# A change to a kernel

A Trainium2 kernel in raw Bass. Each change is traced through the code before it is run; then its result is given, and at the end why.

## The inputs

From the reference program:

~~~python
D_MODEL = 1024
BATCH = 1
SEQ = 512
DEPTH = 1
HEAD_DIM = 64
MIX_WIDTH = D_MODEL
ATTN_WIDTH = MIX_WIDTH // 2
ATTN_Q_HEADS = ATTN_WIDTH // HEAD_DIM
ATTN_KV_HEADS = 2
KV_WIDTH = ATTN_KV_HEADS * HEAD_DIM
WINDOW = 128
ATTN_BLOCK = 128
RWKV_WIDTH = MIX_WIDTH // 4
RWKV_HEADS = RWKV_WIDTH // HEAD_DIM
DECAY_LORA = 64
ICLR_LORA = 64
RWKV_LN_EPS = 64e-5
GLA_VAL_WIDTH = MIX_WIDTH // 4
GLA_HEADS = 4
GLA_VAL_DIM = GLA_VAL_WIDTH // GLA_HEADS
GLA_KEY_WIDTH = GLA_VAL_WIDTH // 2
GLA_KEY_DIM = GLA_KEY_WIDTH // GLA_HEADS
GLA_GATE_LORA = 16
GLA_GATE_NORMALIZER = 16.0
GLA_CHUNK = 64
IN_SPLITS = (ATTN_WIDTH, KV_WIDTH, KV_WIDTH, ATTN_WIDTH,
             3 * RWKV_WIDTH, RWKV_WIDTH,
             GLA_KEY_WIDTH, GLA_KEY_WIDTH, GLA_VAL_WIDTH, GLA_VAL_WIDTH)
IN_WIDTH = 2 * ATTN_WIDTH + 2 * KV_WIDTH + 4 * RWKV_WIDTH + 2 * GLA_KEY_WIDTH + 2 * GLA_VAL_WIDTH
NORM_EPS = 1e-6
DEPTH_2 = 2
N_META = 16
BLOCK_Q = 128
ROPE_THETA = 10000.0
RMS_EPS = 1e-6
def setup_inputs(seed=0):
    out = dict(first_inputs(seed))
    for name, value in second_inputs(seed + 1).items():
        if name != "x":
            out[name + "_2"] = value
    return out
def setup_inputs(seed=0):
    import zlib
    import numpy as np
    out = dict(_drawn_inputs(seed))
    spreads = {}
    factors = {'attn_sinks': 4.357,
     'rwkv_mu_w': 8.0,
     'rwkv_a0': 4.001,
     'rwkv_k_k': 5.165,
     'rwkv_k_a': 2.887,
     'rwkv_ln_w': 3.394,
     'rwkv_ln_b': 4.687,
     'gla_gk_b': 3.448,
     'gla_norm_w': 3.373,
     'da_lambda_q1_2': 8.0,
     'da_subln_2': 3.265,
     'dsa_norm_2': 4.327,
     'dsa_idx_k_norm_2': 5.623,
     'ffn_norm_2': 2.877,
     'ffn_conv_b_2': 2.923}
    for name, (base, spread) in spreads.items():
        noise = np.random.default_rng([zlib.crc32(name.encode()), seed]).standard_normal(out[name].shape)
        drawn = base * np.exp(spread * noise) if base else spread * noise
        out[name] = __import__('jax').numpy.asarray(drawn.astype(out[name].dtype))
    for name, factor in factors.items():
        out[name] = (out[name] * factor).astype(out[name].dtype)
    return out
~~~

## The kernel

This version passes the check below. Parts that the changes do not touch are left out, as marked.

~~~python
import math
from contextlib import ExitStack
import numpy as np
from concourse import mybir
P = 128
D = 1024
KT = D // P
T1 = 512
META = 16
T2 = T1 + META
HALF = T2 // 2
KEEP = META - 4
# ... lines 13 to 55 left out
def build(nc, ins, out_t):
# ... lines 57 to 61 left out
    AX = mybir.AxisListType
# ... lines 63 to 67 left out
    class Steps:
        def __init__(self, eng, counter):
            self.eng, self.counter, self.n = eng, counter, 0
        def did(self, ins):
            ins.then_inc(self.counter, 1)
            self.n += 1
            return ins
        def settle(self):
            self.eng.wait_ge(self.counter, self.n)
        def link(self, ins):
            self.did(ins)
            self.settle()
    psum = ctx.enter_context(nc.psum_tensor("banks", [P, 8, 512], F32))
# ... lines 81 to 100 left out
    ARENA = 31040
    arena = first.enter_context(nc.sbuf_tensor("arena", [P, ARENA], F32))
# ... lines 103 to 110 left out
        def take(self, *dims):
            n = int(np.prod(dims))
            v = self.base[:, self.at:self.at + n]
            self.at += n
            assert self.at <= self.size, (self.at, self.size)
            names = "abcd"[:len(dims)]
            if len(dims) == 1:
                return v
            return v.rearrange("p (" + " ".join(names) + ") -> p " + " ".join(names), **dict(zip(names[:-1], dims[:-1])))
# ... lines 120 to 175 left out
    cg.at = tail_at - att_at
    g_at = cg.take(4, T1)
    g_es = cg.take(2, T1)
    g_end = att_at - front + cg.at
    g_o = arena[:, front:front + 2 * T1].rearrange("p (j t) -> p j t", j=2)
    cr = Carve(arena[:, front:ARENA], ARENA - front)
# ... lines 182 to 193 stand in the diff
    r_kk = gv
    r_e = r_e_flat.rearrange("p (e i t) -> p e i t", e=3, i=2)
    r_zr = r_e_flat[:, 0:4 * T1].rearrange("p (q m t) -> p m q t", q=2, m=16)
    r_z2 = r_e_flat[:, 4 * T1:6 * T1].rearrange("p (m t) -> p m t", m=16)
    r_z1 = r_zs.rearrange("p i t -> p (i t)").rearrange("p (m t) -> p m t", m=16)
    E_DEC, E_UP, E_DOWN = 0, 1, 2
    agate_flat = agate.rearrange("p k t -> p (k t)")
    r_b = agate_flat[:, 0:2 * T1].rearrange("p (i t) -> p i t", i=2)
    r_bon = agate_flat[:, 2 * T1:4 * T1].rearrange("p (i t) -> p i t", i=2)
    r_dec = sg
# ... lines 204 to 216 stand in the diff
    glamask = first.enter_context(nc.sbuf_tensor("glamask", [P, 7, T1 // 2], U8))
    diagmask = first.enter_context(nc.sbuf_tensor("diagmask", [P, P], U8))
    gblock = first.enter_context(nc.sbuf_tensor("gblock", [P, 256], F32))
    reset64 = first.enter_context(nc.sbuf_tensor("reset64", [P, T1], F32))
# ... lines 221 to 226 left out
        def take(self, name, at, dims):
            if at > self.at:
                rounded.enter_context(nc.sbuf_tensor("ahead_of_" + name, [P, at - self.at], F32))
            self.at = at + int(np.prod(dims))
            return rounded.enter_context(nc.sbuf_tensor(name, [P, *dims], F32R))
# ... lines 232 to 263 left out
    cb.at = ARENA2 - 8 * 2 * T2 - 5 * 1024
# ... lines 265 to 283 left out
    KEYS = slice(META, T2)
    LATER = slice(P, T2)
# ... lines 286 to 313 left out
    names = """once_dve once_pe once_act r_sums r_pointwise r_inputs r_norm_pe r_norm_dve r_norm_act slot_used params_in x_in consts_in meta_in out_stored dve_step act_step
# ... lines 315 to 319 left out
        r_n0 r_nready r_tps r_tsb r_xps x_upd r_wps r_wsb r_wtsb r_mps r_ups r_usb r_kps r_sps r_ssb r_dps r_dsb r_yps r_ysb
# ... lines 321 to 326 left out
    S = {n: sem(n) for n in names}
# ... lines 328 to 373 left out
    def r_bank(i, b):
        return psum[:, 4 * i + b, :]
    def r_out(i, b, c, s, n=64):
        return psum[64 * s:64 * s + 64, 4 * i + b, n * c:n * c + n]
    def items(v, i):
        return v[:, 8 * i:8 * i + 8]
    def eye64(n):
        return rmask[:, 256:320].rearrange("p (a m) -> p a m", a=1).to_broadcast([P, n, 64])
# ... lines 382 to 442 left out
    def unit_blocks(v):
        hd, n = DA_UNITS[v]
        if n == 1:
            return [(0, 0, slice(2 * P, 3 * P)), (1, 1, slice(0, 2 * P))]
        return [(0, n, slice(0, keys(n)))]
    def unit_sums(v, u):
        return 2 * (DA_COLS.index(DA_UNITS[v]) - (DA_UNITS[v][1] == 1) + u)
    def unit_cols(hd):
        first = DA_COLS.index((hd, 0))
        return slice(first, first + 4)
    DSA_UNITS = [(p, n) for p in range(8) for n in range(1, 4)]
    DSA_UNITS[12:12] = [(None, 0), (None, 1)]
    def dsa_maps(v):
        p, n = DSA_UNITS[v]
        if n == 1:
            return [[(2 * j + c, c, b, at) for c in range(2)] for j, (b, at) in enumerate(((1, slice(0, 2 * P)), (0, slice(2 * P, 3 * P))))]
        return [[(c, c, n, slice(0, keys(n)))] for c in range(2)]
# ... lines 460 to 476 left out
    END = (slice(META, META + T1 // 2), slice(META + T1 // 2, T2))
    def tokens(v):
        return slice((0, KEEP, META)[max(0, v - 4)], T2)
# ... lines 480 to 485 left out
    def tensor_block2(pe):
        mm = nc.tensor.matmul
# ... lines 488 to 494 left out
        def both(g, w, x, j, k, first, last, parts=ALL):
# ... lines 496 to 506 left out
        def project(s0, groups, v, free, after=None, parts=ALL, between=None, parts_of=None, pair_of=lambda g: g):
# ... lines 508 to 530 left out
        def dsa_scores(v):
# ... lines 532 to 539 left out
            else:
                for part in dsa_maps(v):
                    for _, c, b, at in part:
                        r = slice(64 * c, 64 * c + 64)
                        last = mm(psum[:, 2 * (v % 2) + c, at], qs[r, p, b * P:(b + 1) * P], kz[r, p, 0:keys(b)], start=True, stop=True)
            last.then_inc(S["a_sc"], 1)
        def dsa_attention():
# ... lines 547 to 559 left out
            def values(v):
# ... lines 561 to 572 left out
                else:
                    for b, at in dsa_blocks(v):
                        o = slice(b * P, (b + 1) * P) if n == 1 else slice(0, P)
# ... lines 576 to 594 left out
        def da_scores(v):
# ... lines 596 to 607 left out
            if hd is None:
                for a in range(2):
                    for par in range(2):
                        for g in range(4):
                            for c in range(2):
                                r = slice(64 * c, 64 * c + 64)
# ... lines 614 to 617 left out
            else:
                for _, b, at in unit_blocks(v):
                    for c in range(2):
                        r = slice(64 * c, 64 * c + 64)
# ... lines 622 to 638 left out
        def da_values_of(v):
# ... lines 640 to 646 left out
            if hd is None:
                pe.wait_ge(S["v_tok"], 9)
                for j, (_, kj) in enumerate(TILES):
                    for g in range(4):
                        r = slice(32 * g, 32 * g + 32)
# ... lines 652 to 821 left out
        def index_weights():
            pe.wait_ge(S["once_dve"], 2)
            for k in range(KT):
                r = slice(32 * (k % 4), 32 * (k % 4) + 32)
# ... lines 826 to 835 left out
        def index_scores(g, k):
# ... lines 837 to 853 left out
            for c in range(2):
                r = slice(64 * c, 64 * c + 64)
# ... lines 856 to 958 left out
    def weight_high(act, n):
        if n >= N_SLOTS:
            return
        if n < S_DA:
            act.wait_ge(S["slot_used"], n - SPLIT + 1 if n >= S_SPLIT + SPLIT else S_IN1)
            act.wait_ge(*ring_loaded(n))
            nc.scalar.activation(ring_hi(n), ring_slot(n), ACT.Copy).then_inc(S["w_hi_done"], 1)
# ... lines 966 to 970 left out
        nc.scalar.activation(split_at(n)[1], split_at(n)[0].bitcast(F32), ACT.Copy, scale=-1.0).then_inc(S["w_negated"], 1)
    def act_block2(act, st):
        A = nc.scalar.activation
# ... lines 974 to 1006 left out
        def to_tokens(j):
            act.wait_ge(S["v_tr"], 9 + j + 1)
            A(vtok[:, 0:4, j * P:(j + 1) * P], psum[:, 6, :].rearrange("p (n m) -> p n m", n=4), ACT.Copy)
            A(vtok[0:16, 4, j * P:(j + 1) * P], psum[0:16, 7, 0:P], ACT.Copy).then_inc(S["v_tok"], 1)
        def output_high(j, base, func=ACT.Copy, **kw):
            act.wait_ge(S["hd_tr"], base + j + 1)
            A(o_hi[:, j, 0:4 * P], turned(j), func, **kw).then_inc(S["o_hi"], 1)
        def last_high(layer, func=ACT.Copy, **kw):
# ... lines 1015 to 1030 left out
        def da_to_tokens(j):
            act.wait_ge(S["v_tr"], j + 1)
            A(vtok[:, 0:4, j * P:(j + 1) * P], psum[:, 4, :].rearrange("p (n m) -> p n m", n=4), ACT.Copy).then_inc(S["v_tok"], 1)
        def da_tails_to_tokens():
            act.wait_ge(S["v_tr"], 9)
            A(vtok[0:16, 4, :].rearrange("p (a m) -> p a m", a=2), psum[0:16, 6:8, :], ACT.Copy).then_inc(S["v_tok"], 1)
        def da_attention():
            def copy(v):
# ... lines 1039 to 1043 left out
                last = A(pt[:, v % 2, 0:w], psum[:, turn_bank(v), 0:w], ACT.Copy)
# ... lines 1045 to 1090 left out
        def dsa_attention():
            def copy(v):
# ... lines 1093 to 1096 left out
                if p is None:
                    A(pt2[:, v % 2, 0, :], psum[:, 4, :], ACT.Copy)
                    A(pt2[0:16, v % 2, 1, 0:P], psum[0:16, 5, 0:P], ACT.Copy).then_inc(S["a_pt"], 1)
                else:
                    w = keys(n) + P * (n == 1)
                    A(pt2[:, v % 2, :, 0:w], psum[:, 4:6, 0:w], ACT.Copy).then_inc(S["a_pt"], 1)
            def high(first, end):
                for p in range(first, end):
                    act.wait_ge(S["a_o"], outputs_done(max(DSA_UNITS.index((p, 3)), LAST_AT[1])))
                    A(o_hi[:, p, :], oT[:, p, :], ACT.Copy).then_inc(S["o_hi"], 1)
# ... lines 1107 to 1114 left out
        def ffn(i, v, s_up):
            t = tokens(v + 1)
            def product_high(m):
                act.wait_ge(S["prod_done"], FT * i + m + 1)
                A(a_hi[:, m, t], u_c[:, (2 * m + 1) % 4, t], ACT.Copy).then_inc(S["a_hi_done"], 1)
# ... lines 1120 to 1165 left out
        st.link(A(k_inv, k_inv, ACT.Ln, bias=eps_col))
        A(k_inv, k_inv, ACT.Exp, scale=-0.5).then_inc(S["once_act"], 1)
# ... lines 1168 to 1207 left out
    def vector_block2(ve, st):
        V = nc.vector
# ... lines 1210 to 1222 left out
        def scale_tables():
            st.did(V.tensor_tensor(cosT, cosT, rs[:, :], ALU.mult))
            st.link(V.tensor_tensor(sinT, sinT, rs[:, :], ALU.mult))
        def tables_times(f):
            st.did(V.tensor_scalar(cosT, cosT, f, None, ALU.mult))
# ... lines 1228 to 1273 left out
        def da_soft(v):
# ... lines 1275 to 1278 left out
            else:
                for u, b, at in unit_blocks(v):
                    last = V.tensor_reduce(stat[:, v % 4, 4 * u:4 * u + 2], psum[:, 2 * (v % 2):2 * (v % 2) + 2, at], AX.X, ALU.min)
# ... lines 1282 to 1294 left out
        def da_attention():
            def out(hd):
                ve.wait_ge(S["a_pv"], DA_UNITS.index((hd, 3 if hd is not None else 4)) + 1)
                o = psum[:, item_bank(hd), :]
                if hd is None:
                    st.link(V.tensor_scalar(otok[:, 4, 0:P], o[:, 0:P], col("parity", 0), None, ALU.mult))
                    V.scalar_tensor_tensor(out=otok[:, 4, 0:P], in0=o[:, P:2 * P], scalar=col("parity", 1), in1=otok[:, 4, 0:P],
                                           op0=ALU.mult, op1=ALU.add).then_inc(S["a_o"], 1)
                else:
                    V.tensor_copy(otok[:, 0:4, hd * P:(hd + 1) * P], o.rearrange("p (n m) -> p n m", n=4)).then_inc(S["a_o"], 1)
            def square_sums(hd):
                ve.wait_ge(S["hd_sq"], DA_ITEMS.index(hd) + 1)
                if hd is None:
                    V.tensor_reduce(osum[:, LAST_COL:LAST_COL + 1], osq[:, 4:5, :], AX.X, ALU.add).then_inc(S["hd_sum"], 1)
                else:
                    V.tensor_reduce(osum[:, unit_cols(hd)], osq[:, 0:4, :], AX.X, ALU.add).then_inc(S["hd_sum"], 1)
            def variance(a, b, items):
                ve.wait_ge(S["hd_sum"], items)
# ... lines 1313 to 1318 left out
            def scale(hd):
# ... lines 1320 to 1324 left out
                V.tensor_tensor(o, o, r.to_broadcast([P, 4, P]), ALU.mult).then_inc(S["hd_done"], 1)
# ... lines 1326 to 1374 left out
        def dsa_attention():
            def normalise(v):
                p, n = DSA_UNITS[v]
                maps = [(0, 0, None, slice(0, T2))] if p is None else [m for part in dsa_maps(v) for m in part]
# ... lines 1379 to 1384 left out
            def out(v):
                p, n = DSA_UNITS[v]
                if p is None:
                    ve.wait_ge(S["a_pv"], values_done(v) - 1)
                    V.tensor_copy(last_rows_sb[:, v % 2, :], psum[:, 6 + v % 2, 0:P]).then_inc(S["a_o"], 1)
                else:
                    first = 0 if n == 1 else n
                    ve.wait_ge(S["a_pv"], values_done(v))
                    V.tensor_copy(oT[:, p, first * P:(n + 1) * P], psum[:, 6 + v % 2, 0:(n + 1 - first) * P]).then_inc(S["a_o"], 1)
            def out_last(v):
# ... lines 1395 to 1397 left out
                for c in range(2):
                    r = slice(64 * c, 64 * c + 64)
# ... lines 1400 to 1424 left out
        def ffn(i, v, s_up, s_down, base, gain=None):
# ... lines 1426 to 1429 left out
            taps = [slice(t.start + j, T2 + j) for j in range(3)]
# ... lines 1431 to 1461 left out
        for g in range(KT + 2):
            if g < KT:
                st.did(V.scalar_tensor_tensor(out=y1(g), in0=y1(g), scalar=small[:, 16 + g:17 + g], in1=rs[:, 0:T1], op0=ALU.mult, op1=ALU.mult))
# ... lines 1465 to 1471 left out
        st.did(V.tensor_scalar(stat2[:, 4:5], stat2[:, 4:5], -LAMBDA_INIT, None, ALU.add))
# ... lines 1473 to 1475 left out
        st.did(V.scalar_tensor_tensor(out=cosT, in0=cosT, scalar=-0.125, in1=rs[:, :], op0=ALU.mult, op1=ALU.mult))
        st.link(V.scalar_tensor_tensor(out=sinT, in0=sinT, scalar=-0.125, in1=rs[:, :], op0=ALU.mult, op1=ALU.mult))
        for i in range(8):
# ... lines 1479 to 1481 left out
            if i == 0:
                V.tensor_tensor(wi_w, wi_w, col("dsa_norm", 0, 8).rearrange("p (k o) -> p k o", o=1).to_broadcast([P, KT, 32]), ALU.mult).then_inc(S["once_dve"], 1)
# ... lines 1484 to 1498 left out
        V.scalar_tensor_tensor(out=k_inv, in0=bank(6), scalar=1.0 / P, in1=k_rs, op0=ALU.mult, op1=ALU.mult).then_inc(S["once_dve"], 1)
        ve.wait_ge(S["once_act"], 3)
        st.did(V.tensor_tensor(k_rs[0:64], cosT[0:64, KEYS], k_inv[0:64], ALU.mult))
# ... lines 1502 to 1514 left out
        def index_sums(u):
# ... lines 1516 to 1526 left out
            if p == 3:
                d = sel[0:w, n - 1, n * P:n * P + w]
                st.did(V.tensor_tensor(d, d, causalf[0:w, 0:w], ALU.add))
# ... lines 1530 to 1543 left out
        for g in range(7, G_V + 1):
            if g % 2:
                i = 10 + (g - 7) // 2
                rope(i, S_DSA, g - 2)
                if i == 16:
                    ve.wait_ge(S["zeroed"], 3)
                    for c in range(2):
                        r = slice(64 * c, 64 * c + 64)
# ... lines 1552 to 1575 left out
        last = KT - 1
# ... lines 1577 to 1593 left out
    def _(sp):
# ... lines 1595 to 1626 left out
        for dst, name in ((bones, "bones"), (causalf[:, :], "causalf"), (rmask[:, :], "rmask"),
# ... lines 1628 to 1634 left out
        def dsa_scatter(i):
            sp.wait_ge(S["rope_done"], i + 1)
            for r in range(4):
                m = 4 * ((i - 8) % 2 if i < 10 else (i - 10) % 4) + r
                dst = (qi_sb if i < 10 else qs if i < 14 else kz)[:, m // 2, :]
                for half, src in enumerate((rope_t(i, 0), rope_t(i, 3))):
                    at = 64 * (m % 2) + 32 * half
                    t = LATER if i < 10 else slice(0, T2)
# ... lines 1643 to 1653 left out
    def _(pe):
        mm = nc.tensor.matmul
# ... lines 1656 to 1673 left out
        for k in range(KT):
            last = mm(psum[:, 6 + k // 4, k % 4 * P:(k % 4 + 1) * P], c_col[:, k:k + 1].to_broadcast([P, P]), ident[:, :], start=True, stop=True)
# ... lines 1676 to 1678 left out
        def ada_quad(q):
            for m in range(4 * q, 4 * q + 4):
                pe.wait_ge(w_loaded[m % RING], 16 * (m // RING + 1))
            for k in range(KT):
                r = slice(32 * (k % 4), 32 * (k % 4) + 32)
# ... lines 1684 to 1697 left out
        def gate_rank(first):
            for k in range(first, first + 4):
                r = slice(32 * (k % 4), 32 * (k % 4) + 32)
# ... lines 1701 to 1754 left out
        def s1_scores(u):
# ... lines 1756 to 1762 left out
            for s in range(2):
                r = slice(64 * s, 64 * s + 64)
# ... lines 1765 to 1777 left out
        def s1_values(u):
# ... lines 1779 to 1785 left out
            for b in range(blocks):
                for s in range(2):
                    r = slice(64 * s, 64 * s + 64)
# ... lines 1789 to 1801 left out
        def spread_columns(out, src):
            for n in range(4):
                for s in range(2):
                    last = mm(out[64 * s:64 * s + 64, n * P:(n + 1) * P], src[:, 2 * n + s:2 * n + s + 1].to_broadcast([P, 64]), ident[:, :],
                              start=True, stop=True)
            return last
        def g_scores(lv):
# ... lines 1809 to 1814 left out
            for c in range(4):
                t = slice(c * P, (c + 1) * P)
                for hd in range(4):
                    r = slice(32 * hd, 32 * hd + 32)
                    if lv < 7:
                        o = slice(c * 64, (c + 1) * 64)
# ... lines 1821 to 1825 left out
        def g_outputs(c):
            if c >= 2:
                pe.wait_ge(S["g_ost"], c - 1)
            t = slice(c * P, (c + 1) * P)
# ... lines 1830 to 1908 left out
        def both_heads(out, lhs, rhs, start=True, stop=True):
            for s in range(2):
                r = slice(64 * s, 64 * s + 64)
                last = mm(out(s), lhs[r], rhs[r], start=start, stop=stop)
            return last
        def products(m):
            o = 256 * (m % 2)
            both_heads(lambda s: psum[64 * s:64 * s + 64, m // 2, o:o + P], r_z1[:, m, :], r_zr[:, m, :, :])
            last = both_heads(lambda s: psum[64 * s:64 * s + 64, m // 2, o + P:o + 2 * P], r_z2[:, m, :], r_zr[:, m, :, :])
# ... lines 1918 to 1928 left out
        def turn(k):
            if k >= 2:
                pe.wait_ge(S["r_toksb"], k - 1)
            else:
                pe.wait_ge(S["r_masked"], 4 * k + 4)
            for m in (2 * TURNS[k], 2 * TURNS[k] + 1):
                at = 64 * (m % 8)
                for q, src in enumerate((r_zr[:, m, 0, :], r_z1[:, m, :], r_z2[:, m, :], zb[:, 4 + m // 8, 1 + at:65 + at])):
# ... lines 1937 to 1942 stand in the diff
            else:
                pe.wait_ge(S["r_nready"], 2 * (lv - 1) + i + 1)
            for c in range(8):
                m = 8 * i + c
                if lv == 1 and c == 0:
# ... lines 1948 to 1966 stand in the diff
            for i in range(2):
                level_t(lv, i)
                if lv < 4:
                    turn(2 * lv + i)
            if lv:
# ... lines 1972 to 1974 left out
        for i in range(2):
            for c in range(8):
                last = both_heads(lambda s: r_out(i, 2, c, s), r_pr[:, 8 * i + c, 2, :], r_tok[:, 8 * i + c, 3, :])
            last.then_inc(S["r_wps"], 1)
        for i in range(2):
# ... lines 1980 to 1996 stand in the diff
                m = 8 * i + c
                last = both_heads(lambda s: r_out(i, 0, c, s), r_wtt[:, m, :], r_tok[:, m, 1, :])
            last.then_inc(S["r_mps"], 1)
        for i in range(2):
            pe.wait_ge(S["r_usb"], i + 1)
            for c in range(7):
                m = 8 * i + c
                both_heads(lambda s: r_out(i, 2, c, s), r_tok[:, m, 1, :], r_ub[:, m, :], stop=False)
                last = both_heads(lambda s: r_out(i, 2, c, s), r_tok[:, m, 2, :], r_tok[:, m, 3, :], start=False)
# ... lines 2006 to 2009 left out
        for c in range(1, 7):
            for i in range(2):
                m = 8 * i + c
                pe.wait_ge(S["r_ssb"], i + 1 if c == 1 else r_last(i, c - 1))
                both_heads(lambda s: r_out(i, 1 if c % 2 else 3, 0, s), r_mt[:, m, :], r_s[:, m, :]).then_inc(S["r_sps"], 1)
        for i in range(2):
            pe.wait_ge(S["r_ssb"], r_last(i, 6))
            for c in range(8):
                m = 8 * i + c
                last = both_heads(lambda s: r_out(i, 0, c, s), r_wt[:, m, :], r_s[:, m, :])
            last.then_inc(S["r_dps"], 1)
        for i in range(2):
            pe.wait_ge(S["r_dsb"], i + 1)
            for c in range(8):
                m = 8 * i + c
                both_heads(lambda s: r_out(i, 2, c, s), r_s[:, m, :], r_zr[:, m, 1, :], stop=False)
                both_heads(lambda s: r_out(i, 2, c, s), r_u[:, m, :], r_pr[:, m, 1, :], start=False, stop=False)
                last = both_heads(lambda s: r_out(i, 2, c, s), r_tok[:, m, 3, :], r_pr[:, m, 3, :], start=False)
            last.then_inc(S["r_yps"], 1)
        for i in range(2):
            pe.wait_ge(S["r_ysb"], i + 1)
            mm(r_bank(i, 1), bones, sg[:, i, :], start=True, stop=True).then_inc(S["r_norm_pe"], 1)
        for i in range(2):
            pe.wait_ge(S["r_norm_act"], i + 1)
            column_sums(r_bank(i, 3), r_bon[:, i, :]).then_inc(S["r_norm_pe"], 1)
        for i in range(2):
            pe.wait_ge(S["r_norm_dve"], i + 5)
            spread_columns(r_bank(i, 0), r_cols[:, 16 + 8 * i:24 + 8 * i]).then_inc(S["r_norm_pe"], 1)
# ... lines 2038 to 2054 left out
    def _(pool):
        g = nc.gpsimd
        g.memset(zb[:, :, 0:1], 0.0).then_inc(S["zeroed"], 1)
        def g_distance(lv):
            n = T1 // (2 << lv)
            e, b = g_e(lv), g_b.rearrange("p (n w) -> p n w", w=2 << lv)
            edge = b[:, :, (1 << lv) - 1:1 << lv].to_broadcast([P, n, 1 << lv])
# ... lines 2062 to 2065 left out
        for lv in range(5):
# ... lines 2067 to 2069 left out
        for lv in range(5, 7):
            pool.wait_ge(S["g_lvl"], lv - 4)
            g_distance(lv)
        for lv in range(1, 6):
            for i in range(2):
                if lv == 1:
                    pool.wait_ge(S["r_masked"], 4 * i + 4)
                else:
                    pool.wait_ge(S["r_tps"], 2 * (lv - 2) + i + 1)
                    if lv == 2:
                        pool.wait_ge(S["x_upd"], i + 1)
                g.tensor_tensor(items(r_n[:, lv % 2], i), items(r_pr, i)[:, :, 0, :], lvlmask[:, lv:lv + 1, :].to_broadcast([P, 8, 64]),
# ... lines 2082 to 2084 left out
    def _(act):
        A = nc.scalar.activation
        st = Steps(act, S["act_step"])
        act.wait_ge(S["c_in"], 16)
        act.wait_ge(S["head_dve"], 2)
        st.link(A(eps_col, ones[:, 0:1], ACT.Copy, scale=EPS))
# ... lines 2091 to 2099 left out
        for q in range(1, N_QUADS):
            act.wait_ge(S["slot_used"], 4 * q + 4)
            A(ada_row[:, q, :], psum[:, 2 + q, :], ACT.Copy).then_inc(S["ada_copied"], 1)
        for k in range(KT):
            act.wait_ge(S["h1_set"], k + 1)
            A(h1_hi(k), h1[:, k, 1:T1 + 1], ACT.Copy).then_inc(S["x_hi"], 1)
        weight_high(act, S_SPLIT)
        weight_high(act, S_SPLIT + 1)
        def take(item):
            if item == 1:
                act.wait_ge(S["slot_used"], S_SPLIT)
            elif item < 8 and item != 0:
                act.wait_ge(S["slot_used"], S_IN1 + item)
            elif item == 0:
                act.wait_ge(S["lora_done"], 1)
            elif item < 13:
                act.wait_ge(S["lora_done"], 2 + item - 8)
            else:
                act.wait_ge(S["slot_used"], S_IN1 + item - 6 + 1)
            return in_bank(item)
        def evac(dst, item, func=ACT.Copy, part=slice(0, P), **kw):
# ... lines 2121 to 2126 left out
        evac(low[0:64, :], 0, ACT.Tanh, slice(0, 64))
        evac(low[64:P, :], 0, part=slice(64, P)).then_inc(done, 1)
# ... lines 2129 to 2157 left out
        A(v1tok, psum[:, 7, 0:512].rearrange("p (a b) -> p a b", a=4), ACT.Copy).then_inc(S["v1_tok"], 1)
# ... lines 2159 to 2167 left out
        def s1_copy(u):
# ... lines 2169 to 2173 left out
            A(pt1[:, u % 2, 0:w], psum[:, 6, 0:w], ACT.Copy).then_inc(S["s1_pt"], 1)
# ... lines 2175 to 2199 left out
        for j in range(2):
            act.wait_ge(S["g_tr"], j + 1)
            A(g_vt[:, :, j * P:(j + 1) * P], psum[:, 6 + j, 0:512].rearrange("p (c m) -> p c m", c=4), ACT.Copy).then_inc(S["g_trc"], 1)
        act.wait_ge(S["g_tr"], 3)
        A(g_kt[:, 0:3, :], psum[:, 6, 0:384].rearrange("p (c m) -> p c m", c=3), ACT.Copy).then_inc(S["g_trc"], 1)
        late(8)
        for lv in range(5, 7):
# ... lines 2207 to 2209 left out
        for i in range(2):
            A(r_kk[:, i, :], zk[:, i, :], ACT.Copy, scale=col("k_k", i))
# ... lines 2212 to 2214 left out
        A(r_dec, sg, ACT.Copy, scale=-math.exp(-0.5)).then_inc(S["r_pointwise"], 1)
# ... lines 2216 to 2229 left out
        for c in range(4):
            act.wait_ge(S["g_ops"], c + 1)
            A(g_o[:, 0:2, c * P:(c + 1) * P], psum[:, c % 2, 0:2 * P].rearrange("p (j t) -> p j t", j=2), ACT.Copy).then_inc(S["g_ost"], 1)
# ... lines 2233 to 2243 left out
        def r_tokens(k):
            act.wait_ge(S["r_tokps"], k + 1)
            m = 2 * TURNS[k]
            A(r_tok[:, m:m + 2, :, :], psum[:, 4 * (k % 2) + 3, :].rearrange("p (u q m) -> p u q m", u=2, q=4), ACT.Copy).then_inc(S["r_toksb"], 1)
        def r_copy(dst, i, b, **kw):
            return A(items(dst, i), r_bank(i, b).rearrange("p (u m) -> p u m", u=8), ACT.Copy, **kw)
        for lv in range(6):
# ... lines 2251 to 2257 stand in the diff
            act.wait_ge(S["r_wps"], i + 1)
            r_copy(r_t1, i, 2).then_inc(S["r_wsb"], 1)
        for i in range(2):
            act.wait_ge(S["r_wps"], 2 + 2 * i + 2)
            r_copy(r_wt, i, 1, scale=-1.0).then_inc(S["r_wsb"], 1)
            act.wait_ge(S["r_ups"], i + 1)
            r_copy(r_ub, i, 3).then_inc(S["r_usb"], 1)
        def out_high(k):
            A(mix_hi(k), mix[:, k, :], ACT.Copy).then_inc(S["x_hi"], 1)
        for i in range(2):
            act.wait_ge(S["r_yps"], i + 1)
            A(sg[:, i, :], r_bank(i, 2), ACT.Copy).then_inc(S["r_ysb"], 1)
# ... lines 2270 to 2286 left out
        for g in range(N_OUT):
# ... lines 2288 to 2290 left out
            if g < N_OUT - 1:
                A(y1(g), bank(OUT_BANKS[g]), ACT.Copy)
# ... lines 2293 to 2297 left out
        A(y1(N_OUT - 1), bank(OUT_BANKS[N_OUT - 1]), ACT.Copy)
# ... lines 2299 to 2303 left out
    def _(ve):
        V = nc.vector
        st = Steps(ve, S["dve_step"])
# ... lines 2307 to 2309 left out
        for k in range(4, KT):
            st.did(V.tensor_tensor(hn1[:, k, 0:T1], h[:, k, META:T2], h[:, k, META:T2], ALU.mult))
        st.settle()
        for k in (4, 6):
            st.did(V.tensor_tensor(hn1[:, k, 0:T1], hn1[:, k, 0:T1], hn1[:, k + 1, 0:T1], ALU.add))
        st.settle()
# ... lines 2316 to 2318 left out
        mu = cols[:, COL["mu_w"][0]:COL["mu_w"][0] + 2 * KT].rearrange("p (a k o) -> p k a o", a=2, o=1).to_broadcast([P, KT, 2, 64])
# ... lines 2320 to 2326 left out
        def normed(first, end):
            ve.wait_ge(S["norm_std"], 1)
            for k in range(first, end):
                st.did(V.tensor_tensor(h1[:, k, 1:T1 + 1], h[:, k, META:T2], rs[:, 0:T1], ALU.mult))
            st.settle()
# ... lines 2332 to 2394 left out
        V.scalar_tensor_tensor(out=norm_tmp[:, 0:T1], in0=gz, scalar=-1.0, in1=gz, op0=ALU.mult, op1=ALU.min).then_inc(S["g_absz"], 1)
# ... lines 2396 to 2398 left out
        st.link(V.scalar_tensor_tensor(out=gz, in0=gz, scalar=0.0, in1=norm_tmp[:, 0:T1], op0=ALU.min, op1=ALU.subtract))
# ... lines 2400 to 2403 left out
        def s1_max(u):
# ... lines 2405 to 2410 left out
            for s in range(2):
                st.did(V.tensor_tensor_reduce(out=p1[:, u % 2, s, 0:w], in0=psum[:, 2 * (u % 2) + s, 0:w],
                                              in1=alibi[:, g + 4 * s, 256 - w:256], scale=0.125, scalar=-BIG, op0=ALU.add, op1=ALU.max,
                                              accum_out=small[:, o + s:o + s + 1]))
            st.settle()
# ... lines 2416 to 2428 left out
        def s1_gate(u):
            n, g = divmod(u, 4)
            t = slice(n * P, (n + 1) * P)
# ... lines 2432 to 2455 left out
        V.tensor_tensor(g_d[:, 1, :].rearrange("p (n w) -> p n w", w=P), b128[:, :, P - 1:P].to_broadcast([P, 4, P]), b128, ALU.subtract).then_inc(S["g_cum"], 1)
# ... lines 2457 to 2460 left out
        def g_take(lv):
            if lv == 0:
                ve.wait_ge(S["g_zero"], 1)
            for hd in range(0, 4, 2):
# ... lines 2465 to 2468 left out
                if lv < 7:
                    at = g_at[:, hd:hd + 2, :].rearrange("p h (n a w) -> p h n a w", a=2, w=1 << lv)[:, :, :, 1, :]
                    shape = [P, 2, T1 // 2]
                    V.copy_predicated(at, glamask[:, lv:lv + 1, :].to_broadcast(shape).rearrange("p h (n w) -> p h n w", w=1 << lv),
                                      psum[:, b:b + 2, 0:T1 // 2].rearrange("p h (n w) -> p h n w", w=1 << lv)).then_inc(S["g_taken"], 1)
                else:
                    for h in (hd, hd + 1):
                        last = V.copy_predicated(g_at[:, h, :].rearrange("p (c m) -> p c m", c=4), diagmask[:, :].rearrange("p (a m) -> p a m", a=1).to_broadcast([P, 4, P]),
# ... lines 2477 to 2479 left out
        def g_state():
            ve.wait_ge(S["g_sd"], 1)
            for c, at in enumerate(G_STATE_AT):
                st.did(V.tensor_tensor(g_s[:, c, :], psum[:, at[0], at[1]:at[1] + 256], gblock[:, :], ALU.mult))
            st.settle()
# ... lines 2485 to 2525 left out
        st.did(V.tensor_tensor(zk, zk, r_bon, ALU.mult))
        st.did(V.tensor_copy(r_el.rearrange("p (i c o) -> p i c o", i=2, o=1), r_e[:, E_UP].rearrange("p i (c t) -> p i c t", c=8)[:, :, :, 63:64]))
        ve.wait_ge(S["r_sums"], 2)
        st.did(V.tensor_tensor(r_kk, r_kk, psum[:, 6:8, :], ALU.mult))
        beside_low(10)
        g_take(6)
        st.settle()
# ... lines 2533 to 2536 left out
        st.did(V.tensor_tensor(r_e[:, E_UP], zr, r_e[:, E_UP], ALU.mult))
        beside_low(11)
        ve.wait_ge(S["r_pointwise"], 6)
        st.did(V.tensor_tensor(r_e[:, E_DEC], r_kk, r_e[:, E_DEC], ALU.mult))
        st.settle()
# ... lines 2542 to 2548 left out
            V.reciprocal(g_cols[:, 8 * j:8 * j + 8], g_cols[:, 8 * j:8 * j + 8]).then_inc(S["g_ovar"], 1)
        ve.wait_ge(S["in1_evac"], ITEMS - 1)
        ve.wait_ge(S["slot_used"], S_IN1 + N_IN1)
        st.link(V.tensor_tensor(r_zs, r_kk, r_e[:, E_DOWN], ALU.mult))
        V.tensor_tensor(r_e[:, E_DOWN], zk, r_e[:, E_DOWN], ALU.mult).then_inc(S["r_inputs"], 1)
# ... lines 2554 to 2559 stand in the diff
            V.tensor_tensor(r_pr[:, 2 * b:2 * b + 2].rearrange("p u q m -> p u (q m)"), psum[:, b, :].rearrange("p (u m) -> p u m", u=2),
                            masks, ALU.mult).then_inc(S["r_masked"], 1)
        def first_level(i):
            ve.wait_ge(S["r_masked"], 4 * i + 4)
            V.tensor_tensor(items(r_n[:, 0], i), items(r_pr, i)[:, :, 0, :], lvlmask[:, 0:1, :].to_broadcast([P, 8, 64]), ALU.mult).then_inc(S["r_n0"], 1)
# ... lines 2565 to 2569 left out
        for b in range(4):
            masked(b)
        first_level(0)
        for b in range(4, 8):
            masked(b)
# ... lines 2575 to 2594 stand in the diff
            ve.wait_ge(S["r_wps"], 2 + 2 * i + 1)
            V.tensor_scalar(items(r_wtt, i), r_whole(i, 0), -1.0, None, ALU.mult).then_inc(S["r_wtsb"], 1)
        st.link(V.memset(r_s.rearrange("p (i c) m -> p i c m", i=2)[:, :, 0, :], 0.0))
        for i in range(2):
            ve.wait_ge(S["r_mps"], i + 1)
            V.tensor_tensor(items(r_mt, i), r_whole(i, 0), eye64(8), ALU.add).then_inc(S["r_wtsb"], 1)
        for i in range(2):
            ve.wait_ge(S["r_kps"], i + 1)
            V.tensor_tensor(r_s[:, 8 * i + 1:8 * i + 8], r_whole(i, 2, 7),
                            r_el[:, 8 * i:8 * i + 7].rearrange("p (u o) -> p u o", o=1).to_broadcast([P, 7, 64]), ALU.mult).then_inc(S["r_ssb"], 1)
        for c in range(1, 7):
            for i in range(2):
                m = 8 * i + c
                ve.wait_ge(S["r_sps"], 2 * (c - 1) + i + 1)
                V.scalar_tensor_tensor(out=r_s[:, m + 1, :], in0=r_bank(i, 1 if c % 2 else 3)[:, 0:64], scalar=r_el[:, m:m + 1], in1=r_s[:, m + 1, :],
                                       op0=ALU.mult, op1=ALU.add).then_inc(S["r_ssb"], 1)
        for i in range(2):
            ve.wait_ge(S["r_dps"], i + 1)
            V.tensor_tensor(items(r_u, i), r_whole(i, 0), items(r_ub, i), ALU.add).then_inc(S["r_dsb"], 1)
# ... lines 2614 to 2617 left out
        for i in range(2):
            ve.wait_ge(S["r_norm_pe"], i + 1)
            V.scalar_tensor_tensor(out=sg[:, i, :], in0=r_bank(i, 1), scalar=-1.0 / 64, in1=sg[:, i, :], op0=ALU.mult, op1=ALU.add).then_inc(S["r_norm_dve"], 1)
        out_low(0)
        out_low(1)
        for i in range(2):
            ve.wait_ge(S["r_norm_pe"], i + 3)
            V.tensor_scalar(r_cols[:, 16 + 8 * i:24 + 8 * i], r_bank(i, 3)[:, 0:8], 1.0 / 64, 64e-5, ALU.mult, ALU.add).then_inc(S["r_norm_dve"], 1)
# ... lines 2626 to 2632 left out
        for i in range(2):
            ve.wait_ge(S["r_norm_pe"], i + 5)
            st.link(V.scalar_tensor_tensor(out=r_zs[:, i, :], in0=sg[:, i, :], scalar=col("ln_w", i), in1=r_bank(i, 0), op0=ALU.mult, op1=ALU.mult))
# ... lines 2636 to 2651 left out
        V.tensor_copy(eye16b[0:16, :].rearrange("p (a m) -> p a m", a=8), ident[0:16, 0:16].rearrange("p (a m) -> p a m", a=1).to_broadcast([16, 8, 16]))
# ... lines 2653 to 2670 left out
def _pad_cols(w, n):
    return np.concatenate([w, np.zeros((w.shape[0], n - w.shape[1]), w.dtype)], axis=1)
# ... lines 2673 to 2677 left out
def _layout(a):
    f = {k: np.asarray(v) for k, v in a.items()}
    one = {k: (v[0] if v.ndim and v.shape[0] == 1 else v) for k, v in f.items()}
    w_in = one["w_in"]
    cut = np.cumsum([512, 128, 128, 512, 768, 256, 128, 128, 256, 256])
    aq, ak, av, ag, rkv, rg, gq, gk, gv, gg = np.split(w_in, cut[:-1], axis=1)
# ... lines 2684 to 2686 left out
    lora1 = np.concatenate([one["rwkv_w1"], one["rwkv_a1"]], axis=1)
    w_out = one["w_out"]
    w_out = np.concatenate([w_out[:512].reshape(8, 64, D)[pairs].reshape(512, D), w_out[512:]], axis=0)
    dsa = one["dsa_w_in_2"]
    dq, dk, dv, qi, ki, wi = np.split(dsa, np.cumsum([1024, 1024, 1024, 512, 64]), axis=1)
# ... lines 2692 to 2695 left out
    def swapped(x, axis):
        return np.roll(x, 32, axis=axis)
    ada_order = np.array([[2 * q, 2 * q + 1, 8 + 2 * q, 9 + 2 * q] for q in range(N_QUADS)] + [[6, 14, 7, 15]]).reshape(-1)
    streams = [
# ... lines 2700 to 2707 left out
        _groups(np.concatenate([ki, swapped(ki, 1)], axis=1)), _groups(_rope_split(qi, 8)),
# ... lines 2709 to 2712 left out
    weights = np.concatenate(streams, axis=0)
# ... lines 2714 to 2724 left out
    parts = {
# ... lines 2726 to 2731 left out
        "ffn_norm": np.concatenate([_vec(v) for v in f["ffn_norm_2"]], axis=1), "final_norm": _vec(f["final_norm_2"]),
        "conv_w": np.concatenate([block_cols(f["ffn_conv_w_2"][i, j]) for i in range(2) for j in range(3)], axis=1),
        "conv_b": np.concatenate([block_cols(f["ffn_conv_b_2"][i]) for i in range(2)], axis=1),
        "lam_q": np.stack([np.concatenate([one[f"da_lambda_q{i}_2"], zero64]) for i in (1, 2)], axis=1),
        "lam_k": np.stack([np.concatenate([one[f"da_lambda_k{i}_2"], zero64]) for i in (1, 2)], axis=1),
        "idx_norm": np.concatenate([one["dsa_idx_k_norm_2"], swapped(one["dsa_idx_k_norm_2"], 0)])[:, None],
        "sinks": np.broadcast_to(one["attn_sinks"][None, :], (P, 8)),
        "parity": np.stack([(np.arange(P) // 16 + j + 1) % 2 for j in range(2)], axis=1).astype(w_in.dtype),
# ... lines 2740 to 2742 left out
    columns = np.concatenate([parts[n] for n, _ in COLUMNS], axis=1)
# ... lines 2744 to 2752 left out
def _constants():
# ... lines 2754 to 2764 left out
    rmask = np.concatenate([strict, incl, -1.0 * strict, incl, (j % 64) == q64], axis=1)
# ... lines 2766 to 2774 left out
    gla = np.stack(gla, axis=1)
# ... lines 2776 to 2779 left out
    return {
        "ident": eye, "bones": same64.astype(f32),
        "causalf": causal.astype(f32),
        "alibi": alibi.astype(f32), "rmask": rmask.astype(f32), "lvlmask": np.stack(lvl, axis=1).astype(f32),
# ... lines 2784 to 2787 left out
def kernel(**inputs):
    import concourse.bacc as bacc
    from concourse.bass_utils import run_bass_kernel_spmd
    arrays = {f"in_{k}": np.ascontiguousarray(v) for k, v in _layout(inputs).items()}
    nc = bacc.Bacc("TRN2", target_bir_lowering=False, num_devices=1)
    ins = {k[3:]: nc.dram_tensor(k, v.shape, mybir.dt.from_np(v.dtype), kind="ExternalInput").ap() for k, v in arrays.items()}
# ... lines 2794 to 2798 left out
~~~

## The check

Each version is built for the chip and then run in the instruction-level simulator with its race detector on. The run must end, and the outputs must be finite and agree with the reference within bounds. A version can fail by a data race, a semaphore race, a deadlock, NaN or inf, wrong values, a read of memory that it has not written, or a refusal by the build. The simulator fills memory that was never written with NaN and refuses most reads of bytes that still belong to an earlier tile. The race detector takes semaphore waits and drains, with what follows from them, as order. Queue order serves between TensorE's matmuls and transposes, except in the row-tile case below; on another engine it does not order a compute instruction's write after an earlier compute instruction's read, whatever the distance. It also counts as data races, when nothing orders them, two engines on one PSUM bank and 32-partition quadrant, reads included; two matmuls from different row tiles of one tiling mode into one bank and quadrant; and two Pool instructions in which different Q7 cores both read or both write the same 16 partitions, the cores being counted from each operand's start partition. A wait on an engine's compute instruction covers its earlier compute instructions. Most reads of SBUF or PSUM bytes last written under another tensor's name are refused, padding included.

## Change 1, to the kernel above

~~~diff
--- before.py
+++ after.py
@@ -182,12 +182,16 @@
     r_pr = cr.take(16, 4, 64)
     r_tok_at = cr.at
     r_tok = cr.take(16, 4, 64)
-    r_x = cr.take(16, 2, 64)
+    r_xt = cr.take(16, 64)
+    r_t1 = cr.take(16, 64)
+    r_x = r_t1.rearrange("p m t -> p (m t)").rearrange("p (m a t) -> p m a t", a=2, t=32)
     r_n = cr.take(2, 16, 64)
     cr.at = max(cr.at, g_end)
     r_e_flat = cr.take(3 * 2 * T1)
     r_el = cr.take(16)
     r_cols = cr.take(32)
+    eye32 = cr.take(32)
+    halfmask = cr.take(2)
     assert front + cr.at <= h1_tail_at
     cr.at = max(cr.at, h1_tail_at - front)
     r_zs = cr.take(2, T1)
@@ -204,13 +208,12 @@
     r_sq = r_bon
     r_mt = r_n[:, 0, :, :]
     r_s = r_n[:, 1, :, :]
-    r_t1 = r_x[:, :, 0, :]
     ck = Carve(hn_raw, KT * (T2 + 1))
-    r_t = ck.take(16, 64)
+    r_u = ck.take(16, 64)
+    r_t = r_u[:, :, 0:32]
     r_wt = ck.take(16, 64)
     r_wtt = ck.take(16, 64)
     r_ub = ck.take(16, 64)
-    r_u = r_t
     y1_buf = Carve(arena[:, front:ARENA], ARENA - front).take(KT, T1)
     rmask = first.enter_context(nc.sbuf_tensor("rmask", [P, 5 * 64], F32))
     lvlmask = first.enter_context(nc.sbuf_tensor("lvlmask", [P, 6, 64], F32))
@@ -1937,6 +1940,11 @@
                     last = both_heads(lambda s: psum[64 * s:64 * s + 64, 4 * (k % 2) + 3, 256 * (m % 2) + 64 * q:256 * (m % 2) + 64 * q + 64],
                                       src, rmask[:, 256:320])
             last.then_inc(S["r_tokps"], 1)
+        def four_blocks(out, lhs, rhs):
+            for b in range(4):
+                last = mm(out(slice(32 * b, 32 * b + 32)), lhs(slice(32 * b, 32 * b + 32), b % 2), rhs(slice(32 * b, 32 * b + 32), b % 2),
+                          start=True, stop=True)
+            return last
         def level_t(lv, i):
             if lv == 0:
                 pe.wait_ge(S["r_n0"], i + 1)
@@ -1948,19 +1956,28 @@
                     pe.wait_ge(S["x_upd"], i + 1)
                 elif lv > 1 and c % 4 == 0:
                     pe.wait_ge(S["x_upd"], 2 + 4 * (lv - 2) + 2 * i + c // 4 + 1)
-                last = both_heads(lambda s: r_out(i, 0, c, s), r_n[:, lv % 2, m, :], r_x[:, m, 0, :] if lv else rmask[:, 256:320])
+                if lv < 5:
+                    last = four_blocks(lambda r: psum[r, 4 * i, 32 * c:32 * c + 32], lambda r, q: r_n[r, lv % 2, m, 32 * q:32 * q + 32],
+                                       lambda r, q: r_x[r, m, 0, :] if lv else rmask[r, 256 + 32 * q:288 + 32 * q])
+                else:
+                    for s in range(2):
+                        r, below = slice(64 * s, 64 * s + 32), slice(64 * s + 32, 64 * s + 64)
+                        last = mm(psum[below, 4 * i, 32 * c:32 * c + 32], r_n[r, lv % 2, m, 32:64], r_x[r, m, 0, :], start=True, stop=True)
             last.then_inc(S["r_tps"], 1)
         def level_x(lv, i):
             pe.wait_ge(S["r_tsb"], 2 * (lv - 1) + i + 1)
             for c in range(8):
                 m = 8 * i + c
                 if lv < 5:
-                    both_heads(lambda s: psum[64 * s:64 * s + 64, 4 * i + 1 + c // 4, P * (c % 4):P * (c % 4) + 64], r_x[:, m, 1, :], r_t[:, m, :])
-                    last = both_heads(lambda s: psum[64 * s:64 * s + 64, 4 * i + 1 + c // 4, P * (c % 4) + 64:P * (c % 4) + P], r_t[:, m, :], r_x[:, m, 1, :])
+                    at = 64 * (c % 4)
+                    four_blocks(lambda r: psum[r, 4 * i + 1 + c // 4, at:at + 32], lambda r, q: r_x[r, m, 1, :], lambda r, q: r_t[r, m, :])
+                    last = four_blocks(lambda r: psum[r, 4 * i + 1 + c // 4, at + 32:at + 64], lambda r, q: r_t[r, m, :], lambda r, q: r_x[r, m, 1, :])
                     if c % 4 == 3:
                         last.then_inc(S["r_xps"], 1)
                 else:
-                    last = both_heads(lambda s: r_out(i, 1, c, s), r_t[:, m, :], r_x[:, m, 1, :])
+                    for s in range(2):
+                        above, r = slice(64 * s, 64 * s + 32), slice(64 * s + 32, 64 * s + 64)
+                        last = mm(psum[above, 4 * i + 1, 32 * c:32 * c + 32], r_t[r, m, :], r_x[r, m, 1, :], start=True, stop=True)
             if lv == 5:
                 last.then_inc(S["r_xps"], 1)
         for lv in range(6):
@@ -1980,17 +1997,17 @@
             pe.wait_ge(S["x_upd"], 18 + i + 1)
             for c in range(8):
                 m = 8 * i + c
-                last = both_heads(lambda s: r_out(i, 0, c, s), r_x[:, m, 1, :], r_tok[:, m, 0, :])
+                last = both_heads(lambda s: r_out(i, 0, c, s), r_xt[:, m, :], r_tok[:, m, 0, :])
             last.then_inc(S["r_wps"], 1)
             for c in range(8):
                 m = 8 * i + c
-                last = both_heads(lambda s: r_out(i, 1, c, s), r_tok[:, m, 0, :], r_x[:, m, 1, :])
+                last = both_heads(lambda s: r_out(i, 1, c, s), r_tok[:, m, 0, :], r_xt[:, m, :])
             last.then_inc(S["r_wps"], 1)
         for i in range(2):
             pe.wait_ge(S["r_wsb"], i + 1)
             for c in range(8):
                 m = 8 * i + c
-                last = both_heads(lambda s: r_out(i, 3, c, s), r_x[:, m, 1, :], r_t1[:, m, :])
+                last = both_heads(lambda s: r_out(i, 3, c, s), r_xt[:, m, :], r_t1[:, m, :])
             last.then_inc(S["r_ups"], 1)
             pe.wait_ge(S["r_wtsb"], i + 1)
             for c in range(8):
@@ -2251,7 +2268,13 @@
             for i in range(2):
                 if lv:
                     act.wait_ge(S["r_tps"], 2 * lv + i + 1)
-                    r_copy(r_t, i, 0).then_inc(S["r_tsb"], 1)
+                    if lv < 5:
+                        A(items(r_t, i), r_bank(i, 0)[:, 0:256].rearrange("p (u m) -> p u m", u=8), ACT.Copy).then_inc(S["r_tsb"], 1)
+                    else:
+                        for s in range(2):
+                            below = slice(64 * s + 32, 64 * s + 64)
+                            last = A(items(r_t, i)[below], r_bank(i, 0)[below, 0:256].rearrange("p (u m) -> p u m", u=8), ACT.Copy)
+                        last.then_inc(S["r_tsb"], 1)
                 if lv < 4:
                     r_tokens(2 * lv + i)
         for i in range(2):
@@ -2554,6 +2577,8 @@
         beside_low(13)
         ve.wait_ge(S["r_sums"], 3)
         V.tensor_tensor(mix[:, 4:6, :], psum[:, 4:6, :], zv, ALU.mult).then_inc(S["r_inputs"], 1)
+        V.tensor_tensor(eye32, rmask[:, 256:288], rmask[:, 288:320], ALU.add)
+        V.tensor_reduce(out=halfmask, in_=rmask[:, 256:320].rearrange("p (a m) -> p a m", a=2), axis=mybir.AxisListType.X, op=ALU.add)
         masks = rmask[:, 0:256].rearrange("p (a m) -> p a m", a=1).to_broadcast([P, 2, 256])
         def masked(b):
             ve.wait_ge(S["r_prod"], b + 1)
@@ -2575,20 +2600,31 @@
         first_level(1)
         for i in range(2):
             ve.wait_ge(S["r_n0"], i + 1)
-            V.tensor_tensor(items(r_x, i)[:, :, 1, :], items(r_n[:, 0], i), eye64(8), ALU.add)
+            x, n0 = items(r_x, i), items(r_n[:, 0], i)
+            eyes = eye32.rearrange("p (a m) -> p a m", a=1).to_broadcast([P, 8, 32])
+            st.link(V.tensor_tensor(x[:, :, 1, :], n0[:, :, 0:32], n0[:, :, 32:64], ALU.add))
+            V.tensor_tensor(x[:, :, 1, :], x[:, :, 1, :], eyes, ALU.add)
             ve.wait_ge(S["r_tps"], i + 1)
-            V.tensor_tensor(items(r_x, i)[:, :, 0, :], r_bank(i, 0).rearrange("p (u m) -> p u m", u=8), eye64(8), ALU.add).then_inc(S["x_upd"], 1)
+            V.tensor_tensor(x[:, :, 0, :], r_bank(i, 0)[:, 0:256].rearrange("p (u m) -> p u m", u=8), eyes, ALU.add).then_inc(S["x_upd"], 1)
         for lv in range(1, 5):
             for i in range(2):
                 for b in range(2):
                     ve.wait_ge(S["r_xps"], 4 * (lv - 1) + 2 * i + b + 1)
                     ve.wait_ge(S["x_upd"], i + 1 if lv == 1 else 2 + 4 * (lv - 2) + 2 * i + b + 1)
                     x = r_x[:, 8 * i + 4 * b:8 * i + 4 * b + 4]
-                    V.tensor_tensor(x, x, r_bank(i, 1 + b).rearrange("p (u a m) -> p u a m", u=4, a=2), ALU.add).then_inc(S["x_upd"], 1)
+                    V.tensor_tensor(x, x, r_bank(i, 1 + b)[:, 0:256].rearrange("p (u a m) -> p u a m", u=4, a=2), ALU.add).then_inc(S["x_upd"], 1)
+        for i in range(2):
+            ve.wait_ge(S["x_upd"], 2 + 4 * 3 + 2 * i + 2)
+            st.did(V.tensor_tensor(items(r_xt, i).rearrange("p u (a m) -> p u a m", a=2),
+                                   items(r_x, i)[:, :, 1:2, :].to_broadcast([P, 8, 2, 32]),
+                                   halfmask.rearrange("p (u a o) -> p u a o", u=1, o=1).to_broadcast([P, 8, 2, 32]), ALU.mult))
+        st.settle()
         for i in range(2):
             ve.wait_ge(S["r_xps"], 16 + i + 1)
-            x = items(r_x, i)[:, :, 1, :]
-            V.tensor_tensor(x, x, r_bank(i, 1).rearrange("p (u m) -> p u m", u=8), ALU.add).then_inc(S["x_upd"], 1)
+            for s in range(2):
+                above = slice(64 * s, 64 * s + 32)
+                last = V.tensor_copy(items(r_xt, i)[above, :, 32:64], r_bank(i, 1)[above, 0:256].rearrange("p (u m) -> p u m", u=8))
+            last.then_inc(S["x_upd"], 1)
         def r_whole(i, b, n=8):
             return r_bank(i, b)[:, 0:64 * n].rearrange("p (u m) -> p u m", u=n)
         for i in range(2):
~~~

### Trace

1. The hunks, in order.
 - Carving: `r_x` (16,2,64) becomes `r_xt` (16,64) and `r_t1` (16,64). `r_x` is now a (16,2,32) view over `r_t1`. `eye32` and `halfmask` are added.
 - Aliases: `r_t` is the first 32 columns of each `r_u` item in `hn_raw`, and the old `r_t1` alias goes.
 - PE: `four_blocks` runs levels 0 to 4 as 32x32 blocks, into banks 4i, 4i+1 and 4i+2. Level 5 is an off-diagonal 32x32 product. The later products read `r_xt`.
 - ACT: the `r_t` copy shrinks to 256 columns, and to two partition slices at level 5.
 - DVE: builds `eye32` and `halfmask`, reshapes the `r_x` updates, and adds `r_xt` assembly before the last `x_upd` increments (19 and 20).

2. Space. `r_xt` plus `r_t1` take 1024 + 1024 words, as the old `r_x` did. The growth is 32 + 2 words, 136 bytes per partition, guarded by `assert front + cr.at <= h1_tail_at`. The terms of that bound are left out, so the sum cannot be formed. `r_u` has the size of the old `r_t`.

3. Is the block algebra right? At level 0, block b uses rows 32b and `rmask[r, 256 + 32 * q:...]` with q = b%2, the identity block on those rows, so PSUM gets N^T for that block. DVE adds both halves of `n0`, one of which is zero for each row if the level 0 mask stays inside the 32-blocks; `eye32` supplies the diagonal. At level 5, lhsT `r_n[r, 1, m, 32:64]` on the upper rows gives T on the lower partitions. `r_t[below]` times `r_x[below, m, 1]` then gives the upper-right block, copied into `r_xt[above, :, 32:64]`. The diagonal blocks come from `r_x[:, :, 1]` times `halfmask`, which is 1 for the partition's own half. The masks' definitions are partly left out; the indices agree with an upper-triangular N.

4. PSUM columns. `at = 64 * (c % 4)` puts a=0 at `at:at+32` and a=1 at `at+32:at+64`. DVE reads `[:, 0:256]` as (u=4, a=2, m=32). Item c=7 lands in bank 4i+2, columns 192 to 255. These match.

5. Do different row tiles hit one bank and quadrant? In `four_blocks`, block b goes from row tile 32b to quadrant b, so each quadrant sees one row tile. Level 5 sends rows 0 to quadrant 1 of bank 4i, where level 4 wrote from rows 32. Between them PE waited on `r_tsb` for level 4, which follows those matmuls. In bank 4i+1, level 5 writes quadrant 0 from rows 32. Before that, `level_t(5, i)` waited on `x_upd` 2+12+2i+1 and +2, met only after DVE read level 4's output. Both are ordered.

6. New constants. `eye32` is written by a DVE instruction with no increment. The `st.link` on the first `x[:, :, 1, :]` add waits for a later DVE instruction, which covers it before `eyes` is read. `halfmask` is covered the same way. The in-place add after that link is ordered too. DVE's earlier wait on the constants' load is on left-out lines.

7. `r_t` at level 5. ACT writes only the lower slices, and PE reads only `r_t[below]`. No unwritten byte is read. `r_u` overwrites it only after `r_dps`, long after level 5.

8. Overwriting `r_x` through `r_t1`. The old `r_t1` was the a=0 half alone; the new one covers both halves, since item m is words 64m to 64m+63 in either view. Who still reads the a=1 half when ACT runs `r_copy(r_t1, i, 2)`? PE's reads are in `level_t(5)` (a=0) and `level_x(5)` (a=1). They precede the first `r_wps` group in PE program order, and the Trainium skill on TensorE states that matmuls complete in program order. ACT's `act.wait_ge(S["r_wps"], i + 1)` therefore covers PE's reads.

9. The other reader is new: DVE's `st.did(V.tensor_tensor(items(r_xt, i)..., items(r_x, i)[:, :, 1:2, :]..., ALU.mult))`. The chain to ACT's write, for i=0:
 - The last level 4 update raises `x_upd` to 18 (2 from level 0, 16 from levels 1 to 4).
 - `level_t(5, 0)` waits for 15 then 16, and `level_t(5, 1)` for 17 then 18.
 - ACT copies T after `r_tps` 11 and 12 and raises `r_tsb`. `level_x(5, 0)` and `level_x(5, 1)` run.
 - PE then runs the bank 2 products of `r_pr[..., 2, :]` and `r_tok[..., 3, :]` and raises `r_wps` to 1 and 2.
 - ACT passes `r_wps` >= 1 and overwrites items 0 to 7 of `r_x`.

10. Does anything in that chain follow DVE's `r_xt` read? That read comes after `x_upd` 18 on DVE. Its own increment is on `dve_step`, awaited in `st.settle()` by DVE. The next signal to another engine is `x_upd` 19, after `r_xps` 17. PE's `pe.wait_ge(S["x_upd"], 18 + i + 1)` stands after the bank 2 products, hence after `r_wps` 1 and 2. For i=1, ACT needs `r_wps` 2, also from the bank 2 group. No ordering reaches ACT.

11. Could ACT hold it back? ACT's waits between the level 5 `r_t` copy and the `r_t1` copy are all printed: `r_wps` only. PE's lines 1972 to 1974 are left out; they must hold the `level_x` calls, and one line remains. No printed line awaits the `r_xt` assembly before `r_wps`. In time DVE will normally read first, but that is timing, not a semaphore.

12. `r_xt` itself: the assembly is settled before `tensor_copy` writes its upper-right part, and PE reads `r_xt` only after `x_upd` 19 or 20. That hand-over is sound.

13. Forecast: the arithmetic and PSUM use should hold. The fault expected first is a data race in the arena between DVE's read of `r_x[:, :, 1]` and ACT's write of `r_t1` over the same bytes. It is present on every schedule for a detector that follows semaphores. The remaining doubts are the left-out PE line and the carve assertion.

Verdict before the run: it fails with a data race (chance of passing: 8 in 100).

### Result

The version failed with a data race.

~~~text
RaceCondition: Single-core race (core 0)
WRITE(arena) without proper synchronization with prior op READ(arena) which is DVE instruction #408, but this WRITE is only synchronized with DVE instructions through #407.
Prior Instruction I-17717 : DVE TensorTensor wait:S[x_upd]>=16 out=[dt.float32@arena_set+21648:[[31040, 128], [1, 512]]] in=[dt.float32@arena_set+22704:[[31040, 128], [64, 8], [0, 2], [1, 32]], dt.float32@arena_set+28896:[[31040, 128], [0, 8], [1, 2], [0, 32]]] op=AluOpType.mult  update:S[dve_step]++1
Current Instruction I-15490 : ACT Activation wait:S[r_wps]>=1 out=[dt.float32@arena_set+22672:[[31040, 128], [1, 512]]] in=[dt.float32@banks_set+1024:[[4096, 128], [1, 512]], 0, 1, 0] func=ActivationFunctionType.Copy  update:S[r_wsb]++1
~~~

## Trying a fix

Steps 9 to 11 found this fault. DVE #408 is the `r_xt` assembly's read at arena offset 22704 after `x_upd` 16; ACT's write at 22672, waiting on `r_wps` 1, is ordered only through #407. ACT must wait for `x_upd` 19 and 20.

~~~diff
--- before.py
+++ after.py
@@ -2280,4 +2280,5 @@
         for i in range(2):
             act.wait_ge(S["r_wps"], i + 1)
+            act.wait_ge(S["x_upd"], 18 + i + 1)
             r_copy(r_t1, i, 2).then_inc(S["r_wsb"], 1)
         for i in range(2):
~~~

Both assembly reads precede `x_upd` 19 on DVE, so the new waits order them before ACT's overwrites. No cycle arises: DVE reaches 19 and 20 through `r_xps` 17 and 18, which PE raises after ACT's level 5 `r_tsb` increments, and neither needs `r_wsb`. PE already waits for the same two counts. The remaining risk is a fault in the later products or in the block arithmetic that the race hid; it seems small. Chance of passing: 89 in 100.

The patched version passed the check.

The run confirms that ACT's waits on `x_upd` close the race in the simulator; the patched version was not run on a chip. It cures the fault. "ACT must wait for `x_upd` 19 and 20" overstates it: DVE settles both reads before raising 19, so 19 serves for both halves, and 20 adds order. The patch also puts each of ACT's `r_t1` copies after DVE's level 5 copy into `r_xt` for the same half, which the race does not require; the first `r_t1` copy may still overlap DVE's second copy.

## Why change 1 failed

The deciding rule, from the Trainium skill's overview, is that engines run in parallel and synchronise only through semaphores. DVE's `settle()` is a wait of DVE's own and signals no other engine. A chip could therefore overwrite `r_x` before DVE reads it and give wrong values; not run there. In the original kernel `r_t1` was the a=0 half, and DVE's last update touched only the a=1 half.

The trace in hindsight. The forecast was right. Steps 9 and 10 decided it, and they hold. Step 11's "In time DVE will normally read first" is a guess. Step 11 also met a left-out PE line, and the message shows that it brought no order past DVE #407. Step 2 could not total the carve; the failing version built, which settles the carve assertion. Step 3 rested partly on left-out masks; the patched version, which keeps that algebra, settles the values in the simulator.

To carry over. When a buffer is laid over one that another engine later overwrites, trace from the last read, added reads included, to that overwrite's wait; a signal raised before the read issues does not order it.
